# A change to a kernel

A Trainium2 kernel in raw Bass. Each change is traced through the code before it is run; then its result is given, and at the end why.

## The inputs

From the reference program:

~~~python
D_MODEL = 1024
BATCH = 1
SEQ = 512
DEPTH = 1
CTX_LEN = 256
GRID_W = 64
EPS = 1e-6
DN_HEADS = 8
DN_DK = 128
DN_DV = 128
DN_QK = DN_HEADS * DN_DK
DN_V = DN_HEADS * DN_DV
DN_CONV = 3
DN_CHUNK = 64
ATTN_HEADS = 8
ATTN_KV_HEADS = 2
ATTN_GROUP = ATTN_HEADS // ATTN_KV_HEADS
ATTN_DH = 128
ATTN_Q = ATTN_HEADS * ATTN_DH
ATTN_KV = ATTN_KV_HEADS * ATTN_DH
Q_BLOCK = 128
ROPE_THETA = 10000.0
ROPE_FREQS = ATTN_DH // 4
FFN_HIDDEN = 2816
FFN_RES_WEIGHT = 0.5
N_MOD = 9
IN_SIZES = (2 * DN_QK + DN_V, DN_V, 4 * DN_HEADS, ATTN_Q, 2 * ATTN_KV, 2 * D_MODEL)
IN_W = 2 * DN_QK + DN_V + DN_V + 4 * DN_HEADS + ATTN_Q + 2 * ATTN_KV + 2 * D_MODEL
kernel_name = 'hybrid_deltanet_gqa_macaron_prefix_block'
_drawn_inputs = setup_inputs
def setup_inputs(seed: int = 0) -> dict:
    key = jax.random.key(seed)
    ks = jax.random.split(key, 28)
    f32 = jnp.float32
    def nrm(i, shape, std):
        return std * jax.random.normal(ks[i], shape, f32)
    def gain(i, shape):
        return 1.0 + 0.1 * jax.random.normal(ks[i], shape, f32)
    dt = jnp.exp(jax.random.uniform(ks[15], (DEPTH, 2, DN_HEADS), f32, math.log(1e-3), math.log(1e-1)))
    return {
        'x': nrm(0, (BATCH, SEQ, D_MODEL), 1.0),
        'c': nrm(1, (BATCH, D_MODEL), 1.0),
        'ctx': nrm(2, (BATCH, CTX_LEN, D_MODEL), 1.0),
        'c_ctx': nrm(3, (D_MODEL,), 1.0),
        'w_mod': nrm(4, (DEPTH, D_MODEL, N_MOD * D_MODEL), 0.5 * D_MODEL ** -0.5),
        'b_mod': nrm(5, (DEPTH, N_MOD * D_MODEL), 0.01),
        'ffn1_pre': gain(6, (DEPTH, D_MODEL)),
        'ffn1_post': gain(7, (DEPTH, D_MODEL)),
        'ffn1_w_gu': nrm(8, (DEPTH, D_MODEL, 2 * FFN_HIDDEN), D_MODEL ** -0.5),
        'ffn1_w_down': nrm(9, (DEPTH, FFN_HIDDEN, D_MODEL), FFN_HIDDEN ** -0.5),
        'mix_pre': gain(10, (DEPTH, D_MODEL)),
        'mix_post': gain(11, (DEPTH, D_MODEL)),
        'w_in': nrm(12, (DEPTH, D_MODEL, IN_W), D_MODEL ** -0.5),
        'dn_conv': nrm(13, (DEPTH, DN_CONV, 2 * DN_QK + DN_V), DN_CONV ** -0.5),
        'dn_a_log': jnp.log(jax.random.uniform(ks[14], (DEPTH, 2, DN_HEADS), f32, 1.0, 16.0)),
        'dn_dt_bias': dt + jnp.log(-jnp.expm1(-dt)),
        'dn_out_norm': gain(16, (DEPTH, DN_DV)),
        'w_dn_out': nrm(17, (DEPTH, DN_V, D_MODEL), DN_V ** -0.5),
        'attn_q_norm': gain(18, (DEPTH, ATTN_DH)),
        'attn_k_norm': gain(19, (DEPTH, ATTN_DH)),
        'w_attn_out': nrm(20, (DEPTH, ATTN_Q, D_MODEL), ATTN_Q ** -0.5),
        'w_out': nrm(21, (DEPTH, D_MODEL, D_MODEL), D_MODEL ** -0.5),
        'ffn2_pre': gain(22, (DEPTH, D_MODEL)),
        'ffn2_post': gain(23, (DEPTH, D_MODEL)),
        'ffn2_w_gu': nrm(24, (DEPTH, D_MODEL, 2 * FFN_HIDDEN), D_MODEL ** -0.5),
        'ffn2_w_down': nrm(25, (DEPTH, FFN_HIDDEN, D_MODEL), FFN_HIDDEN ** -0.5),
    }
def setup_inputs(seed=0):
    import zlib
    import numpy as np
    out = dict(_drawn_inputs(seed))
    spreads = {}
    factors = {'b_mod': 3.823,
     'ffn1_post': 3.426,
     'attn_q_norm': 8.0,
     'attn_k_norm': 8.0,
     'ffn2_pre': 2.87,
     'ffn2_post': 3.91,
     'dn_out_norm': 3.493}
    for name, (base, spread) in spreads.items():
        noise = np.random.default_rng([zlib.crc32(name.encode()), seed]).standard_normal(out[name].shape)
        drawn = base * np.exp(spread * noise) if base else spread * noise
        out[name] = jnp.asarray(drawn.astype(out[name].dtype))
    for name, factor in factors.items():
        out[name] = (out[name] * factor).astype(out[name].dtype)
    return out
~~~

## The kernel

This version passes the check below. Parts that the changes do not touch are left out, as marked.

~~~python
import numpy as np
import concourse.bass as bass
from concourse import mybir
from concourse.alu_op_type import AluOpType as ALU
from contextlib import ExitStack
ACT = mybir.ActivationFunctionType
AX = mybir.AxisListType
F32 = mybir.dt.float32
F32R = mybir.dt.float32r
BF16 = mybir.dt.bfloat16
I32 = mybir.dt.int32
P = 128
D = 1024
KT = D // P
CTX, SEQ = 256, 512
T = CTX + SEQ
# ... lines 17 to 23 left out
FCH = [8, 8, 6]
# ... lines 25 to 38 left out
MOD_ITERS = {("up", 0): 4, ("down", 0): 2, ("up", 1): 4, ("down", 1): 2, ("up", 2): 2, ("down", 2): 0}
# ... lines 40 to 52 left out
        at = base + j
# ... lines 54 to 58 left out
        self.base, self.it, self.j = base, it, j
    def ahead(self, d):
        return Blk(self.base, self.it, self.j + d)
def build(nc, W, WMOD, XT, VEC, CONV, CA, CB, OUT, XS, GR):
    ctx = ExitStack()
    with ctx:
        base0 = 16512
        def at(name, kb, shape, dt=F32):
            return nc.alloc_sbuf_tensor_at(name, [P] + shape, dt, offset=base0 + int(kb * 1024))
# ... lines 68 to 76 left out
        mod = at("mod", 83.25, [N_MOD, 2])
        drv = at("drv", 84, [6, KT, 2])
        silc = at("silc", 84.5, [KT, 2])
        small = at("small", 84.625, [32])
        gall = at("gall", 85, [H, NG])
        cb = at("cb", 87.5, [14 * P + 2 * SEQ])
        w_mod = at("w_mod", 87.5, [2, KT, P])
        ident, ones, tri_le, tri_ge, swap = (ca[:, i, :] for i in range(5))
        tri2 = ca[:, 2:4, :]
        masks = cb[:, 0:14 * P].rearrange("p (d l m) -> p d l m", d=2, l=LEVELS)
        off_mask, tri_mask = masks[:, 0], masks[:, 1]
        rope_c = cb[:, 14 * P:14 * P + SEQ]
        rope_s = cb[:, 14 * P + SEQ:14 * P + 2 * SEQ]
        X = at("X", 100, [KT, T])
        g_hi = at("g_hi", 124, [8, T], F32R)
        g_lo = at("g_lo", 148, [8, T], F32R)
        Y = at("Y", 172, [KT, T])
        sg = at("sg", 196, [T])
        gt = at("gt", 199, [T])
        w_mod0 = [at("w_mod0", 56, [4, KT * P])] + [at(f"w_mod{4 * i}", 132 + 16 * i, [4, KT * P]) for i in (1, 2, 3)]
        m_part = at("m_part", 203, [4, 2, P])
        m_one = at("m_one", 203, [4, P])
        m0_part = at("m0_part", 196, [len(DVE_MOD0), 2, P])
        y_acc = at("y_acc", 95.5, [T])
        n_sq = at("n_sq", 124, [2, T])
        n_acc = at("n_acc", 130, [T])
# ... lines 103 to 108 stand in the diff
        i_raw = [at(f"i_raw{i}", 147 + 16 * i, [T]) for i in range(2)]
        i_sq = [at(f"i_sq{i}", 150 + 16 * i, [T]) for i in range(2)]
        i_rs = [at(f"i_rs{i}", 153 + 18 * i, [T]) for i in range(2)]
        i_n = [at(f"i_n{i}", 156 + 13 * i, [SEQ]) for i in range(2)]
        a_t1 = at("a_t1", 159, [SEQ])
        a_t2 = at("a_t2", 161, [SEQ])
        a_sw = at("a_sw", 124, [2, SEQ])
        v_raw = [at(f"v_raw{i}", 174 + 3 * i, [T]) for i in range(HKV)]
        a_p = at("a_p", 200, [2, T])
        a_pt = [at("a_pt0", 167, [NCH, SEQ]), at("a_pt1", 184, [NCH, SEQ])]
        a_m = at("a_m", 183, [3, 4])
        ba = at("ba", 184, [T])
        bx = at("bx", 187, [T])
        bt = at("bt", 190, [2, T])
        bg = at("bg", 196, [NCH, 48])
        bgt = at("bgt", 197.25, [3, 96])
        o_dn = at("o_dn", 116, [H, SEQ])
        g_row = at("g_row", 94, [2, NCH, P])
        g_out = at("g_out", 198.5, [P])
        d_l = at("d_l", 132, [2, NCH, P])
        d_t = at("d_t", 138, [2, NCH, P])
        d_r = at("d_r", 144, [2, NCH, P])
        d_q = at("d_q", 150, [2, NCH, P])
        d_s = [at(f"d_s{i}", 156 + 3 * i, [NCH, P]) for i in range(2)]
        d_w = at("d_w", 162, [3, 4, P])
        d_wc = at("d_wc", 162, [2, NCH, P])
# ... lines 135 to 156 left out
        m_a = at("m_a", 196, [SEQ])
        m_b = at("m_b", 198, [SEQ])
        m_s = at("m_s", 94, [2, SEQ])
        y_o = at("y_o", 132, [KT, SEQ])
        ps = ctx.enter_context(nc.psum_tensor("ps", [P, 8, 512], F32))
        S = {}
        def s(name):
            if name not in S:
                S[name] = sem(name)
            return S[name]
# ... lines 167 to 170 left out
        segs_all = [(0, CTX, 0), (CTX, T, 1)]
        segs_x = [(CTX, T, 1)]
# ... lines 173 to 175 left out
        def loop(eng, iters, body, peel=False):
            if iters - peel > 0:
                with eng.Fori(0, iters - peel, 1) as it:
                    body(it)
            if peel:
                body(iters - 1)
# ... lines 182 to 184 left out
        def ffn_parts(b0):
            b, hid = b0, 0
            for c, n in enumerate(FCH):
                yield "up", b, 2 * n, c, hid
                b += 2 * n
                yield "down", b, KT, c, hid
# ... lines 191 to 194 left out
        def _(sp):
            sp.dma_start(vec[:], VEC).then_inc(s("tables_loaded"), 16)
            for i in range(N_MOD0 // 4):
                sp.dma_start(w_mod0[i][:], WMOD[4 * i:4 * i + 4].rearrange("u p n -> p u n")).then_inc(s(f"mod0_loaded{i}"), 16)
                if i == 0:
                    sp.dma_start(X[:], XT.rearrange("(k p) t -> p k t", p=P)).then_inc(s("x_loaded"), 16)
# ... lines 201 to 214 left out
            for k in range(0, KT, 2):
                sp.wait_ge(s("x_new"), 2 * KT + k + 2)
                sp.dma_start(OUT.rearrange("(k p) t -> p k t", p=P)[:, k:k + 2], X[:, k:k + 2, CTX:T]).then_inc(s("stored"), 16)
            sp.wait_ge(s("stored"), 16 * (KT // 2))
        @block.gpsimd
        def _(g):
# ... lines 221 to 225 left out
            g.sem_inc(s("ysq_used"), 1)
# ... lines 227 to 238 left out
            g.dma_start(XS, X[:, :, CTX:T]).then_inc(s("x_spilled"), 16)
# ... lines 240 to 262 left out
            g.tensor_scalar(no_tri[:], tri2, -1.0, -30000.0, ALU.add, ALU.mult).then_inc(s("zeros"), 1)
# ... lines 264 to 301 left out
            g.dma_start(X[:, :, CTX:T], XS).then_inc(s("x_back"), 16)
            g.wait_ge(s("x_back"), 16)
        @block.scalar
        def _(a):
# ... lines 306 to 309 left out
            def step(b):
                a.wait_ge(s("gemm_done"), b.n + 1)
                if not (isinstance(b.n, int) and b.n + 2 >= NBLK):
                    split(b.ahead(2))
            def read_out(b, dst, seg_list, func=ACT.Copy):
                for lo, hi, sg_ in seg_list:
                    last = a.activation(dst(lo, hi), bank(b, sg_), func)
                last.then_inc(psum_read[b.pair], 1)
            def squares(r, src, lo, ready=None):
                q = SQ[r]
                for k in range(KT):
                    if q or k >= 2:
                        a.wait_ge(s("sq_used"), KT * q + k - 1)
                    if ready is not None:
                        a.wait_ge(s("x_new"), ready + k + 1)
                    a.activation(n_sq[:, k % 2, lo:T], src(k), ACT.Square).then_inc(s("sq_ready"), 1)
            def rstd(r, lo):
# ... lines 327 to 330 left out
                segs = segs_all if lo == 0 else segs_x
                for l, h_, sg_ in segs:
                    last = a.activation(n_rs[:, l:h_], ps[:, 4 + sg_, 0:h_ - l], ACT.Ln, bias=eps, scale=1.0 / D)
                last.then_inc(s("ln_ready"), 1)
                a.wait_ge(s("ln_ready"), r + 1)
                a.activation(n_rs[:, lo:T], n_rs[:, lo:T], ACT.Exp, scale=-0.5).then_inc(s("rstd"), 1)
            def pre_norm(r, p, lo):
                if r:
                    squares(r, lambda k: X[:, k, lo:T], lo, KT * (p - 1))
                rstd(r, lo)
                mi = (0, 3, 6)[p]
                for k in range(KT):
# ... lines 343 to 345 left out
                    for l, h_, sg_ in (segs_all if lo == 0 else segs_x):
                        last = a.activation(n_t2[:, k % 2, l:h_], n_t[:, k % 2, l:h_], ACT.Identity,
                                            bias=mod[:, 8 * mi + k, sg_:sg_ + 1], scale=drv[:, 2 * p, k, sg_:sg_ + 1])
                    last.then_inc(s("h_full"), 1)
                    a.wait_ge(s("h_full"), KT * p + k + 1)
                    a.activation(h_hi[:, k, lo:T], n_t2[:, k % 2, lo:T], ACT.Copy).then_inc(s("h_rounded"), 1)
            def ffn(i, b0, seg_list, peel_last):
                lo = seg_list[0][0]
                for kind, b, n, c, hid in ffn_parts(b0):
                    lastpart = peel_last and kind == "down" and c == 2
                    def up(it):
                        for j in range(4):
                            blk = Blk(b, it, j)
                            step(blk)
                            if j % 2 == 0:
                                read_out(blk, lambda l, h_: sg[:, l:h_], seg_list, ACT.Silu)
                            else:
                                a.wait_ge(psum_read[blk.pair], blk.turn + 2)
                                p_ = it * 2 + j // 2
                                a.activation(g_hi[:, bass.ds(p_, 1), lo:T].rearrange("p a n -> p (a n)"), gt[:, lo:T],
                                             ACT.Copy).then_inc(s("g_rounded"), 1)
                    def down(it):
                        for j in range(4):
                            blk = Blk(b, it, j)
                            step(blk)
                            if c == 0:
                                read_out(blk, lambda l, h_: Y[:, bass.ds(it * 4 + j, 1), l:h_].rearrange("p a n -> p (a n)"),
# ... lines 373 to 379 stand in the diff
            a.preload_act_table_set(SILU_SET)
            a.wait_ge(s("small_set"), 1)
            a.wait_ge(s("tables_loaded"), 16)
            a.activation(silc[:], vec[:, V_C:V_C + 2 * KT].rearrange("p (k c) -> p k c", c=2), ACT.Silu).then_inc(s("silc"), 1)
            a.preload_act_table_set(LOG_SET)
            a.wait_ge(s("x_loaded"), 16)
            squares(0, lambda k: X[:, k, :], 0)
            split(Blk(0, 0, 0))
            split(Blk(0, 0, 1))
            pre_norm(0, 0, 0)
            a.preload_act_table_set(SILU_SET)
            ffn(0, B_FFN1, segs_all, False)
            a.preload_act_table_set(LOG_SET)
            all_read(a, B_FFN1 + N_FFN)
            rstd(1, 0)
            pre_norm(2, 1, 0)
            def item_width(i):
                return T if i < HKV else SEQ
            def item_take(i):
                if i >= 2:
                    a.wait_ge(s("at_nrm"), i - 1)
                blk, w = Blk(B_QKV, 0, 1 + i), item_width(i)
                for l, h_, sg_ in (segs_all if w == T else segs_x):
                    o_ = l - (T - w)
                    last = a.activation(i_raw[i % 2][:, o_:o_ + h_ - l], bank(blk, sg_), ACT.Copy)
                last.then_inc(psum_read[blk.pair], 1)
# ... lines 406 to 418 left out
            def gates_take():
                blk = Blk(B_QKV, 0, 0)
                read_out(blk, lambda l, h_: ba[:, l:h_], segs_all)
# ... lines 422 to 450 left out
            for j in range(HKV):
                blk = Blk(B_V, 0, j)
                step(blk)
                read_out(blk, lambda l, h_: v_raw[j][:, l:h_], segs_all)
# ... lines 455 to 505 left out
            def dn_head(h, final):
# ... lines 507 to 544 left out
                def scaled(i):
                    d, c = i // NCH, i % NCH
                    if d < 2:
                        x = a.activation(d_t[:, d, c], d_ktok[:, c], ACT.Identity, scale=hc[:, G_BEG + 6 * d + c:G_BEG + 6 * d + c + 1])
                    else:
                        x = a.activation(d_l[:, 1, c], d_vtok[:, c], ACT.Identity, scale=hc[:, G_BETA + 6 + c:G_BETA + 7 + c])
                    if c == NCH - 1:
                        x.then_inc(s("d_kb" if d < 2 else "d_vb"), 1)
                a.wait_ge(s("d_tokc"), h * 2 + 2)
                for i in range(18):
# ... lines 555 to 557 left out
                    scaled(i)
# ... lines 559 to 586 left out
            def gate(blk, i):
                a.activation(m_s[:, i, :], bank(blk, 1), ACT.Sigmoid).then_inc(psum_read[blk.pair], 1)
            def merged(it):
                a.wait_ge(s("merged"), it + 1)
                a.activation(m_hi[:, bass.ds(it, 1), :].rearrange("p a n -> p (a n)"), m_b[:], ACT.Copy).then_inc(s("m_rounded"), 1)
            round_attention(6, H)
            a.preload_act_table_set(SIGMOID_SET)
            gate(Blk(B_MERGE, 0, 0), 0)
            step(Blk(B_MERGE, 0, 1))
            gate(Blk(B_MERGE, 0, 1), 1)
            a.wait_ge(s("head_done"), H + 1)
            for k in range(H):
                a.activation(odn_hi[:, k], o_dn[:, k], ACT.Copy).then_inc(s("o_rounded"), 1)
            step(Blk(B_MERGE, 0, 2))
            step(Blk(B_MERGE, 0, 3))
            merged(0)
            def merge(it):
                for j in range(4):
                    blk = Blk(B_MERGE, it, j)
                    step(blk)
                    if j < 2:
                        gate(blk, j)
                merged(it)
            with a.Fori(1, KT, 1) as it:
                merge(it)
            def out_proj(it):
# ... lines 613 to 619 stand in the diff
            a.preload_act_table_set(LOG_SET)
            loop(a, KT // 4, out_proj)
            all_read(a, B_OUT + KT)
            rstd(3, CTX)
            pre_norm(4, 2, CTX)
            a.preload_act_table_set(SILU_SET)
            ffn(1, B_FFN2, segs_x, True)
            a.preload_act_table_set(LOG_SET)
            all_read(a, NBLK)
            rstd(5, CTX)
        @block.vector
        def _(v):
            def split(b):
                v.wait_ge(s("w_hi"), b.n + 1)
                v.tensor_tensor(w_lo[:, b.pair], raw[:, b.raw], w_hi[:, b.pair].bitcast(F32), ALU.subtract)\
                 .then_inc(s("w_split"), 1)
            def step(b):
                if not (isinstance(b.n, int) and b.n + 2 >= NBLK):
                    split(b.ahead(2))
            def mod_both(it, u0, j):
                slot, load = j % 2, it * 2 + (u0 // 2 + j // 2)
                v.wait_ge(wmod_loaded[slot], (load + 1) * 16)
                v.wait_ge(s("mod_fold"), load + 1)
                for k in range(KT):
                    for c in range(2):
                        acc = m_part[:, j, c, :]
                        if k == 0:
                            x = v.tensor_scalar(acc, w_mod[:, slot, k, :], silc[:, k, c:c + 1], None, ALU.mult)
                        else:
                            v.wait_ge(s("mod_acc"), it * 56 + (14 * (u0 + j) + 2 * k + c - 1))
                            x = v.scalar_tensor_tensor(acc, w_mod[:, slot, k, :], silc[:, k, c:c + 1], acc, ALU.mult, ALU.add)
# ... lines 651 to 653 left out
            def mod_x(it, u0, j):
# ... lines 655 to 658 left out
                for k in range(KT):
                    acc = m_one[:, j, :]
                    if k == 0:
                        x = v.tensor_scalar(acc, w_mod[:, slot, k, :], silc[:, k, 1:2], None, ALU.mult)
                    else:
                        v.wait_ge(s("mod_acc"), it * 28 + (7 * (n_both + u0 + j) + k))
                        x = v.scalar_tensor_tensor(acc, w_mod[:, slot, k, :], silc[:, k, 1:2], acc, ALU.mult, ALU.add)
# ... lines 666 to 668 left out
            def mod_sums(u0, u1, bank_, c0=0):
                bias = vec[:, V_BMOD + u0:V_BMOD + u1].unsqueeze(2).to_broadcast([P, u1 - u0, 2 - c0])
                return v.tensor_tensor(mod[:, u0:u1, c0:], ps[:, bank_, 2 * u0:2 * u1].rearrange("p (u c) -> p u c", c=2)[:, :, c0:],
                                       bias, ALU.add)
            def derive(i, mi, vcol, add, mul, c0=0):
                gain = vec[:, vcol:vcol + KT].unsqueeze(2).to_broadcast([P, KT, 2 - c0])
                return v.scalar_tensor_tensor(drv[:, i, :, c0:], mod[:, 8 * mi:8 * mi + 8, c0:], add if add else mul, gain,
                                              ALU.add if add else ALU.mult, ALU.mult)
            def sum_squares(r, lo):
                r = SQ[r]
                for k in range(KT):
                    v.wait_ge(s("sq_ready"), KT * r + k + 1)
                    if k == 0:
                        if r:
                            v.wait_ge(s("sq_used"), KT * r)
                        v.tensor_copy(n_acc[:, lo:T], n_sq[:, 0, lo:T]).then_inc(s("sq_used"), 1)
                    else:
                        v.wait_ge(s("sq_used"), KT * r + k)
                        v.tensor_tensor(n_acc[:, lo:T], n_acc[:, lo:T], n_sq[:, k % 2, lo:T], ALU.add).then_inc(s("sq_used"), 1)
            def pre_norm(r, p, lo):
                v.wait_ge(s("rstd"), r + 1)
                def low(k):
                    v.wait_ge(s("h_rounded"), KT * p + k + 1)
                    v.tensor_tensor(h_lo[:, k, lo:T], n_t2[:, k % 2, lo:T], h_hi[:, k, lo:T].bitcast(F32), ALU.subtract)\
                     .then_inc(s("h_ready"), 1)
                for k in range(KT):
                    if k >= 2:
                        v.wait_ge(s("h_full"), KT * p + k - 1)
                    v.tensor_tensor(n_t[:, k % 2, lo:T], X[:, k, lo:T], n_rs[:, lo:T], ALU.mult).then_inc(s("nrm_ready"), 1)
                    if k:
                        low(k - 1)
                low(KT - 1)
# ... lines 701 to 713 stand in the diff
            def mod_tables():
                v.wait_ge(s("mod_fold"), (N_BOTH - N_MOD0) // 2 + (N_MOD - N_BOTH) // 4 + 2)
                mod_sums(N_MOD0, N_BOTH, 6)
                mod_sums(N_BOTH, N_MOD, 6, 1).then_inc(s("mod_out"), 1)
                v.wait_ge(s("mod_out"), 2)
                derive(1, 2, V_POST1, None, 0.5)
                derive(2, 4, V_PREM, 1.0, None)
                derive(3, 5, V_POSTM, None, 1.0, 1)
                derive(4, 7, V_PRE2, 1.0, None, 1)
                derive(5, 8, V_POST2, None, 0.5, 1).then_inc(s("drv"), 1)
            def ffn(i, b0, seg_list, peel_last, mod_from=None):
                lo = seg_list[0][0]
                u0 = mod_from
                pairs = i * HID
                ys = 2 * KT * i
                for kind, b, n, c, hid in ffn_parts(b0):
                    lastpart = peel_last and kind == "down" and c == 2
                    def up(it, b=b, c=c, hid=hid, u0=u0):
                        for j in range(4):
                            blk = Blk(b, it, j)
                            if j % 2 == 0:
                                step(blk)
                            else:
                                v.wait_ge(s("gemm_done"), blk.n + 1)
                                v.wait_ge(psum_read[1 - blk.pair], blk.ahead(-1).turn + 2)
                                v.wait_ge(s("g_ready"), it * 2 + (pairs + hid + j // 2 + 1))
                                for l, h_, sg_ in seg_list:
                                    last = v.tensor_tensor(gt[:, l:h_], sg[:, l:h_], bank(blk, sg_), ALU.mult)
                                last.then_inc(psum_read[blk.pair], 1)
                                step(blk)
                                p_ = it * 2 + j // 2
                                v.wait_ge(s("g_rounded"), it * 2 + (pairs + hid + j // 2 + 1))
                                v.tensor_tensor(g_lo[:, bass.ds(p_, 1), lo:T].rearrange("p a n -> p (a n)"), gt[:, lo:T],
                                                g_hi[:, bass.ds(p_, 1), lo:T].rearrange("p a n -> p (a n)").bitcast(F32),
                                                ALU.subtract).then_inc(s("g_ready"), 1)
                            if u0 is not None and not (c == 2 and isinstance(it, int)):
                                (mod_x if c else mod_both)(it, u0, j)
                            if u0 is not None and c == 2 and isinstance(it, int) and j == 2:
                                mod_tables()
                    def down(it, b=b, c=c, u0=u0):
                        for j in range(4):
                            blk = Blk(b, it, j)
                            step(blk)
                            if c:
                                v.wait_ge(s("gemm_done"), blk.n + 1)
                                yk = Y[:, bass.ds(it * 4 + j, 1), :].rearrange("p a n -> p (a n)")
                                for l, h_, sg_ in seg_list:
                                    last = v.tensor_tensor(yk[:, l:h_], yk[:, l:h_], bank(blk, sg_), ALU.add)
# ... lines 762 to 777 stand in the diff
            zero, one, eps, eps_q = (small[:, i:i + 1] for i in range(4))
            v.memset(zero, 0.0)
            v.memset(one, 1.0)
            v.memset(eps, EPS)
            v.memset(eps_q, EPS * DH).then_inc(s("small_set"), 1)
            v.sem_inc(s("mod_fold"), 1)
            v.memset(m_part[:, 2], 0.0).then_inc(s("mod_part"), 1)
            v.memset(m_part[:, 3], 0.0).then_inc(s("mod_part"), 1)
            sum_squares(0, 0)
            v.wait_ge(s("silc"), 1)
            for i, u in enumerate(DVE_MOD0):
                v.wait_ge(s(f"mod0_loaded{u // 4}"), 16)
                for k in range(KT):
                    for c in range(2):
                        acc, w = m0_part[:, i, c, :], w_mod0[u // 4][:, u % 4, P * k:P * k + P]
                        if k == 0:
                            x = v.tensor_scalar(acc, w, silc[:, k, c:c + 1], None, ALU.mult)
                        else:
                            v.wait_ge(s("mod0_acc"), 14 * i + 2 * k + c - 1)
                            x = v.scalar_tensor_tensor(acc, w, silc[:, k, c:c + 1], acc, ALU.mult, ALU.add)
                        if k < KT - 1:
                            x.then_inc(s("mod0_acc"), 1)
                x.then_inc(s("mod0_part"), 1)
            v.wait_ge(s("tables_loaded"), 16)
            v.wait_ge(s("mod_mm"), N_MOD0)
            mod_sums(0, N_MOD0, 7).then_inc(s("mod_out"), 1)
            v.wait_ge(s("mod_out"), 1)
            derive(0, 1, V_PRE1, 1.0, None).then_inc(s("drv"), 1)
            split(Blk(0, 0, 0))
            split(Blk(0, 0, 1))
            v.wait_ge(s("drv"), 1)
            pre_norm(0, 0, 0)
            ffn(0, B_FFN1, segs_all, False, 0)
            v.wait_ge(s("drv"), 2)
# ... lines 812 to 825 left out
            def item_rotate(i):
# ... lines 827 to 836 left out
                v.tensor_tensor(dst, a_t1[:], a_t2[:], ALU.add).then_inc(s("at_rot"), 1)
            def gates_abs():
# ... lines 839 to 841 left out
                v.tensor_scalar(ba[32:48, :], ba[32:48, :], vec[32:48, V_DT:V_DT + 1], None, ALU.add).then_inc(s("ba_abs"), 1)
# ... lines 843 to 846 left out
                v.tensor_scalar(bx[0:16, :], bt[0:16, 0, :], 1.0, None, ALU.add)
            def gates_softplus():
                v.wait_ge(s("ba_e"), 4)
                v.scalar_tensor_tensor(bt[32:48, 1, :], ba[32:48, :], 0.0, bt[32:48, 0, :], ALU.max, ALU.add)\
# ... lines 851 to 931 left out
            def conv(h, j, blk):
# ... lines 933 to 941 left out
                v.scalar_tensor_tensor(c, d_up[:, lo + 1:lo + 1 + n], tap[1], c, ALU.mult, ALU.add).then_inc(s("tap"), 1)
                v.wait_ge(s("tap"), h * 6 + (2 * j + 2))
                v.scalar_tensor_tensor(c, d_up[:, lo + 2:lo + 2 + n], tap[2], c, ALU.mult, ALU.add).then_inc(s("conv"), 1)
                if j:
                    step(blk)
            def decays(h):
                for d in range(2):
# ... lines 949 to 954 left out
                    v.scalar_tensor_tensor(d_r[:, d, 0:NC_X], d_q[:, d, NC_CTX:], 0.0,
                                           no_tri[:, d, :].unsqueeze(1).to_broadcast([P, NC_X, P]), ALU.max, ALU.add)\
                     .then_inc(s("d_mn"), 1)
            def dn_head(h, final):
# ... lines 959 to 977 left out
                for gr in range(3):
# ... lines 979 to 982 left out
                    v.tensor_tensor(x, x, ident.unsqueeze(1).to_broadcast([P, 2, P]), ALU.add).then_inc(s("t_set"), 1)
# ... lines 984 to 1011 left out
                def new_state(t):
                    for d in range(2):
# ... lines 1014 to 1017 left out
                        else:
                            v.scalar_tensor_tensor(d_st[:, d], d_st[:, d], hc[:, G_DCY + 6 * d + c:G_DCY + 6 * d + c + 1],
                                                   ps[:, 6 + d, 0:P], ALU.mult, ALU.add).then_inc(s("sc_st"), 1)
# ... lines 1021 to 1037 left out
                v.tensor_tensor(d_o[:], d_o[:], ps[:, 2, :], ALU.add).then_inc(s("od_sum"), 1)
# ... lines 1039 to 1064 left out
                v.tensor_tensor(dst[:], bank(blk, 1), m_s[:, i, :], ALU.mult).then_inc(psum_read[blk.pair], 1)
            def merged(it):
                v.wait_ge(psum_read[Blk(B_MERGE, it, 3).pair], Blk(B_MERGE, it, 3).turn + 2)
                v.tensor_tensor(m_b[:], m_a[:], m_b[:], ALU.add).then_inc(s("merged"), 1)
                v.wait_ge(s("m_rounded"), it + 1)
                v.tensor_tensor(m_lo[:, bass.ds(it, 1), :].rearrange("p a n -> p (a n)"), m_b[:],
                                m_hi[:, bass.ds(it, 1), :].rearrange("p a n -> p (a n)").bitcast(F32), ALU.subtract)\
                 .then_inc(s("m_ready"), 1)
            split_attention(6, H)
            step(Blk(B_MERGE, 0, 1))
            for k in range(H):
                v.wait_ge(s("o_rounded"), H + k + 1)
                v.tensor_tensor(odn_lo[:, k], o_dn[:, k], odn_hi[:, k].bitcast(F32), ALU.subtract).then_inc(s("o_split"), 1)
            gated(Blk(B_MERGE, 0, 2), m_b, 0)
            step(Blk(B_MERGE, 0, 2))
            gated(Blk(B_MERGE, 0, 3), m_a, 1)
            step(Blk(B_MERGE, 0, 3))
            merged(0)
            def merge(it):
                for j in range(4):
                    blk = Blk(B_MERGE, it, j)
                    if j >= 2:
                        gated(blk, (m_b, m_a)[j - 2], j - 2)
                    step(blk)
                merged(it)
            with v.Fori(1, KT, 1) as it:
                merge(it)
# ... lines 1092 to 1102 stand in the diff
            ffn(1, B_FFN2, segs_x, True)
            post_norm(5, 2, CTX)
        @block.tensor
        def _(pe):
            def mm(out, lhsT, rhs, start=True, stop=True):
                return pe.matmul(out, lhsT, rhs, start=start, stop=stop)
            def add(out, lhsT, rhs):
                return pe.matmul(out, lhsT, rhs, start=False, stop=True, skip_group_check=True)
            def gemm(b, hi, lo, seg_list, kt=KT, off=0, ready=None):
                pe.wait_ge(s("w_split"), b.n + 1)
                pe.wait_ge(psum_read[b.pair], b.turn + 1)
                for k in range(kt):
                    if ready is not None:
                        pe.wait_ge(ready[0], ready[1] + k + 1)
                    for i, (w, x) in enumerate(((w_hi, hi), (w_hi, lo), (w_lo, hi))):
                        for l, h_, sg_ in seg_list:
                            last = mm(bank(b, sg_), w[:, b.pair, k, :], x[:, k, l - off:h_ - off],
                                      k == 0 and i == 0, k == kt - 1 and i == 2)
                last.then_inc(s("gemm_done"), 1)
            def gemm_pair(b0, hi, lo, seg_list, ready):
                for k in range(KT + 1):
                    for b, kk in ((b0, k), (b0.ahead(1), k - 1)):
                        if not 0 <= kk < KT:
                            continue
                        if kk == 0:
                            pe.wait_ge(s("w_split"), b.n + 1)
                            pe.wait_ge(psum_read[b.pair], b.turn + 1)
                        if b is b0:
                            pe.wait_ge(ready[0], ready[1] + k + 1)
                        for i, (w, x) in enumerate(((w_hi, hi), (w_hi, lo), (w_lo, hi))):
                            for l, h_, sg_ in seg_list:
                                last = mm(bank(b, sg_), w[:, b.pair, kk, :], x[:, kk, l:h_], kk == 0 and i == 0, kk == KT - 1 and i == 2)
                        if kk == KT - 1:
                            last.then_inc(s("gemm_done"), 1)
            def fold(lhsT, n, c):
                col = 2 * (N_MOD0 + n[1]) + c
                at_ = slice(8 * n[0] + col, 8 * n[0] + col + 1) if isinstance(n[0], int) else bass.ds(n[0] * 8 + col, 1)
                return mm(ps[:, 6, at_], lhsT, ones[:, 0:1])
            def fold_both(it, u0, j):
                pe.wait_ge(s("mod_part"), it * 4 + (u0 + j + 1))
                d = -2 if j == 1 else 0
                for i in range(2):
                    for c in range(2):
                        last = fold(m_part[:, d % 4 + i, c, :], (it, u0 + d + i), c)
                last.then_inc(s("mod_fold"), 1)
            def fold_x(it, u0):
                pe.wait_ge(s("mod_part"), it * 4 + (u0 + 2))
                for i in range(4):
                    last = fold(m_one[:, i, :], (it, u0 - 4 + i), 1)
                last.then_inc(s("mod_fold"), 1)
            def sum_squares(r, lo):
                r = SQ[r]
                for k in range(KT):
                    pe.wait_ge(s("sq_ready"), KT * r + k + 1)
                    for l, h_, sg_ in (segs_all if lo == 0 else segs_x):
                        last = mm(ps[:, 4 + sg_, 0:h_ - l], ones, n_sq[:, k % 2, l:h_], k == 0, k == KT - 1)
# ... lines 1159 to 1171 stand in the diff
                pairs = i * HID
                for kind, b, n, c, hid in ffn_parts(b0):
                    if kind == "up":
                        def body(it, b=b, u0=u0, c=c):
                            first = c == 0 and isinstance(it, int)
                            if first:
                                gemm_pair(Blk(b, it, 0), h_hi, h_lo, seg_list, (s("h_ready"), 2 * KT * i))
                            for j in range(4):
                                if not first or j >= 2:
                                    gemm(Blk(b, it, j), h_hi, h_lo, seg_list)
                                if u0 is not None and c == 0 and j % 2:
                                    fold_both(it, u0, j)
                                if u0 is not None and c == 1 and j == 0 and isinstance(it, int):
                                    fold_both(it, u0, 1)
                                elif u0 is not None and c and j == 0:
                                    fold_x(it, u0)
                    else:
                        def body(it, b=b, u0=u0, c=c, hid=hid):
                            for j in range(4):
                                gemm(Blk(b, it, j), g_hi, g_lo, seg_list, FCH[c],
                                     ready=(s("g_ready"), pairs + hid + 1) if j == 0 else None)
                                if u0 is not None and c == 0 and j % 2:
                                    fold_both(it, u0, j)
                                if u0 is not None and c == 1 and j == 0:
                                    fold_x(it, u0)
                    if kind == "up" and (c == 0 or u0 is not None and c == 1):
# ... lines 1198 to 1200 left out
                    else:
                        loop(pe, n // 4, body)
                    if u0 is not None:
                        u0 += 4 * MOD_ITERS[kind, c]
            pe.wait_ge(s("silc"), 1)
            for u in range(N_MOD0):
# ... lines 1207 to 1209 left out
                for k in range(KT):
                    last = mm(ps[:, 7, 2 * u:2 * u + 2], w_mod0[u // 4][:, u % 4, P * k:P * k + P], silc[:, k, :],
# ... lines 1212 to 1215 left out
            for i, u in enumerate(DVE_MOD0):
                pe.wait_ge(s("mod0_part"), i + 1)
                for c in range(2):
                    last = mm(ps[:, 7, 2 * u + c:2 * u + c + 1], m0_part[:, i, c, :], ones[:, 0:1])
                last.then_inc(s("mod_mm"), 1)
            ffn(0, B_FFN1, segs_all, 0)
            sum_partitions(1, 0)
            sum_squares(2, 0)
            def item_sum(i):
# ... lines 1225 to 1227 left out
                if i < HKV:
                    mm(ps[:, 4, 0:CTX], ones, i_sq[i % 2][:, 0:CTX])
                    mm(ps[:, 5, :], ones, i_sq[i % 2][:, CTX:T]).then_inc(s("at_ss"), 1)
                else:
                    mm(ps[:, 4 + i % 2, :], ones, i_sq[i % 2][:, 0:SEQ]).then_inc(s("at_ss"), 1)
# ... lines 1233 to 1237 left out
            def gates_sums():
                pe.wait_ge(s("ba_bg"), 1)
                mm(ps[:, 6, 288:336], tri_le, bg[:, :, 32:40])
                mm(ps[:, 6, 336:384], tri_ge, bg[:, :, 40:48])
                mm(ps[:, 6, 384:480], ones, bg[:, :, 32:48]).then_inc(s("ba_sum"), 1)
# ... lines 1243 to 1253 left out
            gemm_pair(Blk(B_QKV, 0, 0), h_hi, h_lo, segs_all, (s("h_ready"), KT))
            for m in range(N_ITEM + 3):
                if m >= 2:
                    gemm(Blk(B_QKV, 0, m), h_hi, h_lo, segs_all if m <= HKV or m > N_ITEM else segs_x)
# ... lines 1258 to 1265 left out
            def scores(i):
# ... lines 1267 to 1269 left out
                for k in range(2):
                    last = mm(ps[:, 4 + 2 * (i % 2) + k, 0:384], o_at[:, n, P * t:P * t + P],
                              a_kt[:, n // 4, 384 * k:384 * k + 384])
                last.then_inc(s("at_s"), 1)
            def weigh(i):
# ... lines 1275 to 1278 left out
                for c in range(NCH):
                    last = mm(ps[:, 2 + n % 2, P * t:P * t + P], a_v[:, c, n // 4], a_pt[n % 2][:, c, P * t:P * t + P],
# ... lines 1281 to 1307 left out
            def merge_gemm(it, j):
                hi, lo, off = ((h_hi, h_lo, 0), (h_hi, h_lo, 0), (oat_hi, oat_lo, CTX), (odn_hi, odn_lo, CTX))[j]
                gemm(Blk(B_MERGE, it, j), hi, lo, segs_x, off=off, ready=(s("o_split"), H * (j - 2)) if j >= 2 else None)
            def dn_gemm(h, j):
                gemm(Blk(B_DN, h, j), h_hi, h_lo, segs_x if j in (0, 3, 4) else segs_all)
            def dn_head(h, final):
# ... lines 1314 to 1317 left out
                mm(ps[:, 4, :], ones, d_sq[:, 0:SEQ])
                mm(ps[:, 5, 0:CTX], ones, d_sq[:, SEQ:SEQ + CTX])
                mm(ps[:, 6, :], ones, d_sq[:, SEQ + CTX:]).then_inc(s("d_ss"), 1)
# ... lines 1321 to 1328 left out
                for c in range(NCH):
                    kc = d_c[:, 1, off[c]:off[c] + P]
                    last = mm(ps[:, 4 + c // 3, P * (c % 3):P * (c % 3) + P], kc, kc)
# ... lines 1332 to 1335 left out
                for c in range(NC_X):
                    last = mm(ps[:, 6, P * c:P * c + P], d_c[:, 1, off[c + NC_CTX]:off[c + NC_CTX] + P],
# ... lines 1338 to 1344 left out
                for gr in range(3):
                    last = mm(ps[:, TRB[gr], 0:2 * P], zeros[:], no_tri[:].rearrange("p d n -> p (d n)"))
# ... lines 1347 to 1358 left out
                def mid(i):
# ... lines 1360 to 1365 left out
                    for k in range(2):
                        last = mm(ps[:, 2 + i % 2, P * k:P * k + P], d_s[lv % 2][:, 2 * gr + k], d_w[:, gr, 2 + k])
                    last.then_inc(s("sv_q"), 1)
                def grow(i):
                    lv, gr = i // 3 + 1, i % 3
                    pe.wait_ge(s("sv_qc"), h * 18 + (i + 1))
                    for k in range(2):
                        q_, w_ = d_q[:, 0, 2 * gr + k], d_w[:, gr, k]
                        last = add(ps[:, TRB[gr], P * (2 + k):P * (3 + k)], w_, q_)
                        if lv < LEVELS - 1:
                            last = add(ps[:, TRB[gr], P * k:P * k + P], q_, w_)
# ... lines 1377 to 1385 left out
                def solved(gr):
                    pe.wait_ge(s("sv_r"), h * 3 + gr + 1)
                    for d in range(2):
                        for k in range(2):
                            c, o_ = 2 * gr + k, P * (2 * d + k)
                            mm(ps[:, UB[gr], o_:o_ + P], d_r[:, d, c], d_l[:, d, c])
                    for d in range(2):
                        for k in range(2):
                            c, o_ = 2 * gr + k, P * (2 * d + k)
                            last = mm(ps[:, WB[gr], o_:o_ + P], d_t[:, d, c], d_r[:, d, c])
                    last.then_inc(s("uw"), 1)
                def from_state(t):
                    for d in range(2):
                        pe.wait_ge(s("sc_st"), h * 10 + 2 * (t - 1) + d + 1)
                        mm(ps[:, d, 0:P], d_wc[:, d, ORDER[d][t]], d_st[:, d]).then_inc(s("sc_w"), 1)
                    for d in range(2):
                        c = ORDER[d][t]
                        if c >= NC_CTX:
                            mm(ps[:, 2 + d, P * (c - NC_CTX):P * (c - NC_CTX) + P], d_st[:, d], d_qd[:, d, c - NC_CTX], True, False)
                def from_values(t):
                    vn = [d_vn[:, d] if t else d_q[:, d, ORDER[d][t]] for d in range(2)]
                    for d in range(2):
                        if t:
                            pe.wait_ge(s("sc_v"), h * 10 + 2 * (t - 1) + d + 1)
                        if t < NCH - 1:
                            mm(ps[:, 6 + d, 0:P], d_kd[:, d, ORDER[d][t]], vn[d]).then_inc(s("sc_s"), 1)
                    for d in range(2):
                        c = ORDER[d][t]
                        if c >= NC_CTX:
                            mm(ps[:, 2 + d, P * (c - NC_CTX):P * (c - NC_CTX) + P], vn[d], d_at[:, d, c - NC_CTX], False, True)\
# ... lines 1416 to 1438 left out
                mm(ps[:, 7, :], ones, d_sq[:, 0:SEQ]).then_inc(s("od_ss"), 1)
# ... lines 1440 to 1452 left out
            def out_proj(it):
                for j in range(4):
                    gemm(Blk(B_OUT, it, j), m_hi, m_lo, segs_x, off=CTX, ready=(s("m_ready"), 0) if j == 0 else None)
            loop(pe, KT // 4, out_proj)
            sum_partitions(3, CTX)
            sum_squares(4, CTX)
            ffn(1, B_FFN2, segs_x)
            sum_partitions(5, CTX)
ORDER = [list(range(NCH)), list(range(NC_CTX))[::-1] + list(range(NC_CTX, NCH))[::-1]]
def _constants():
# ... lines 1463 to 1467 left out
    ca = np.stack([eye, np.ones((P, P), np.float32), lower.T.astype(np.float32), lower.astype(np.float32), swap], 1)
# ... lines 1469 to 1492 left out
def _ffn_blocks(w_gu, w_down):
    gu = _tiles(w_gu)
    out, hid = [], 0
    for n in FCH:
# ... lines 1497 to 1525 left out
def kernel(**inputs):
# ... lines 1527 to 1530 left out
    args = [nc.dram_tensor(k, a.shape, F32, kind="ExternalInput").ap() for k, a in arrays.items()]
    out = nc.dram_tensor("out", [D, SEQ], F32, kind="ExternalOutput").ap()
    spill = nc.dram_tensor("x_spill", [P, KT, SEQ], F32, kind="Internal").ap()
    rows = nc.dram_tensor("g_rows", [H, 2 * NCH, P], F32, kind="Internal").ap()
# ... lines 1535 to 1537 left out
~~~

## The check

Each version is built for the chip and then run in the instruction-level simulator with its race detector on. The run must end, and the outputs must be finite and agree with the reference within bounds. A version can fail by a data race, a semaphore race, a deadlock, NaN or inf, wrong values, a read of memory that it has not written, or a refusal by the build. The simulator fills memory that was never written with NaN and refuses most reads of bytes that still belong to an earlier tile.

## Change 1, to the kernel above

~~~diff
--- before.py
+++ after.py
@@ -103,6 +103,7 @@
         n_rs = at("n_rs", 133, [T])
         n_t = at("n_t", 136, [2, T])
         n_t2 = at("n_t2", 142, [2, T])
+        n_y = at("n_y", 136, [4, T])
         o_at = at("o_at", 100, [H, SEQ])
         a_kt = at("a_kt", 132, [HKV, T])
         a_v = at("a_v", 138, [NCH, HKV, P])
@@ -373,7 +374,7 @@
                                          seg_list)
                             if c == len(FCH) - 1:
                                 a.wait_ge(psum_read[blk.pair], blk.turn + 2)
-                                a.wait_ge(s("ysq_used"), it * 4 + (18 * i + j + 1))
+                                a.wait_ge(s("ysq_used"), it * 4 + (16 * i + j + 1))
                                 a.activation((sg, gt)[j % 2][:, lo:T], Y[:, bass.ds(it * 4 + j, 1), lo:T].rearrange("p a n -> p (a n)"),
                                              ACT.Square).then_inc(s("ysq"), 1)
                     loop(a, n // 4, up if kind == "up" else down, lastpart)
@@ -613,7 +614,7 @@
                 for j in range(4):
                     blk = Blk(B_OUT, it, j)
                     step(blk)
-                    a.wait_ge(s("ysq_used"), it * 4 + (9 + j + 1))
+                    a.wait_ge(s("ysq_used"), it * 4 + (8 + j + 1))
                     a.activation((m_a, m_b)[j % 2][:], bank(blk, 1), ACT.Square).then_inc(s("ysq"), 1)
                     read_out(blk, lambda l, h_: Y[:, bass.ds(it * 4 + j, 1), l:h_].rearrange("p a n -> p (a n)"), segs_x)
             a.wait_ge(s("gemm_done"), B_OUT)
@@ -701,13 +702,17 @@
             def post_norm(r, p, lo):
                 v.wait_ge(s("rstd"), r + 1)
                 v.wait_ge(s("h_ready"), KT * (p + 1))
+                def scaled(k):
+                    if k >= 4:
+                        v.wait_ge(s("x_new"), KT * p + k - 3)
+                    v.tensor_tensor(n_y[:, k % 4, lo:T], Y[:, k, lo:T], n_rs[:, lo:T], ALU.mult).then_inc(s("yn"), 1)
+                scaled(0)
                 for k in range(KT):
-                    if k >= 2:
-                        v.wait_ge(s("x_new"), KT * p + k - 1)
-                    v.tensor_tensor(n_t[:, k % 2, lo:T], Y[:, k, lo:T], n_rs[:, lo:T], ALU.mult).then_inc(s("yn"), 1)
+                    if k + 1 < KT:
+                        scaled(k + 1)
                     v.wait_ge(s("yn"), KT * p + k + 1)
                     for l, h_, sg_ in (segs_all if lo == 0 else segs_x):
-                        last = v.scalar_tensor_tensor(X[:, k, l:h_], n_t[:, k % 2, l:h_], drv[:, 2 * p + 1, k, sg_:sg_ + 1],
+                        last = v.scalar_tensor_tensor(X[:, k, l:h_], n_y[:, k % 4, l:h_], drv[:, 2 * p + 1, k, sg_:sg_ + 1],
                                                       X[:, k, l:h_], ALU.mult, ALU.add)
                     last.then_inc(s("x_new"), 1)
                 v.wait_ge(s("x_new"), KT * (p + 1))
@@ -762,16 +767,16 @@
                                 last.then_inc(psum_read[blk.pair], 1)
                             if u0 is not None and c < 2:
                                 (mod_x if c else mod_both)(it, u0, j)
-                            if c == len(FCH) - 1:
+                            if c == len(FCH) - 1 and not (isinstance(it, int) and j == 3):
                                 v.wait_ge(s("ysq"), it * 4 + (2 * KT * i + j + 1))
-                                v.wait_ge(s("ysq_used"), it * 4 + (18 * i + j + 2))
+                                v.wait_ge(s("ysq_used"), it * 4 + (16 * i + j + 2))
                                 v.tensor_tensor(y_acc[:, lo:T], y_acc[:, lo:T], (sg, gt)[j % 2][:, lo:T], ALU.add)\
                                  .then_inc(s("ysq_used"), 1)
                     if kind == "down" and c == len(FCH) - 1:
                         v.memset(y_acc[:], 0.0).then_inc(s("ysq_used"), 1)
                     if kind == "down" and c:
                         all_read(v, b - 2 * FCH[c])
-                    loop(v, n // 4, up if kind == "up" else down, lastpart or u0 is not None and kind == "up" and c == 2)
+                    loop(v, n // 4, up if kind == "up" else down, c == 2)
                     if u0 is not None:
                         u0 += 4 * MOD_ITERS[kind, c]
                 all_read(v, b0 + N_FFN)
@@ -1092,11 +1097,12 @@
             def out_proj(it):
                 for j in range(4):
                     step(Blk(B_OUT, it, j))
-                    v.wait_ge(s("ysq"), it * 4 + (KT + j + 1))
-                    v.wait_ge(s("ysq_used"), it * 4 + (9 + j + 2))
-                    v.tensor_tensor(y_acc[:, CTX:T], y_acc[:, CTX:T], (m_a, m_b)[j % 2][:], ALU.add).then_inc(s("ysq_used"), 1)
+                    if not (isinstance(it, int) and j == 3):
+                        v.wait_ge(s("ysq"), it * 4 + (KT + j + 1))
+                        v.wait_ge(s("ysq_used"), it * 4 + (8 + j + 2))
+                        v.tensor_tensor(y_acc[:, CTX:T], y_acc[:, CTX:T], (m_a, m_b)[j % 2][:], ALU.add).then_inc(s("ysq_used"), 1)
             v.memset(y_acc[:], 0.0).then_inc(s("ysq_used"), 1)
-            loop(v, KT // 4, out_proj)
+            loop(v, KT // 4, out_proj, True)
             v.wait_ge(s("x_back"), 16)
             post_norm(3, 1, CTX)
             pre_norm(4, 2, CTX)
@@ -1159,13 +1165,18 @@
                     last.then_inc(s("sq_used"), 1)
             def sum_partitions(r, lo):
                 if r in SQ:
-                    acc = n_acc
+                    acc, last_sq = n_acc, None
                     pe.wait_ge(s("sq_used"), KT * (SQ[r] + 1))
                 else:
-                    acc = y_acc
-                    pe.wait_ge(s("ysq_used"), 9 * (r + 1) // 2 + 1)
-                for l, h_, sg_ in (segs_all if lo == 0 else segs_x):
-                    last = mm(ps[:, 4 + sg_, 0:h_ - l], ones, acc[:, l:h_])
+                    acc, last_sq = y_acc, m_b[:] if r == 3 else gt[:, lo:T]
+                    pe.wait_ge(s("ysq_used"), 8 * (r + 1) // 2 + 1)
+                segs = segs_all if lo == 0 else segs_x
+                for l, h_, sg_ in segs:
+                    last = mm(ps[:, 4 + sg_, 0:h_ - l], ones, acc[:, l:h_], True, last_sq is None)
+                if last_sq is not None:
+                    pe.wait_ge(s("ysq"), KT * (r + 1) // 2)
+                    for l, h_, sg_ in segs:
+                        last = mm(ps[:, 4 + sg_, 0:h_ - l], ones, last_sq[:, l - lo:h_ - lo], False, True)
                 last.then_inc(s("ss_ready"), 1)
             def ffn(i, b0, seg_list, mod_from=None):
                 u0 = mod_from
~~~

### Trace

1. Hunks, in order.
- H1: new `n_y` at 136 KiB, [4, T] fp32, 12 KiB, bytes 136–148 KiB, over `n_t` (136–142) and `n_t2` (142–148).
- H2: ACT `down` wait on `ysq_used`, base 18i becomes 16i.
- H3: ACT `out_proj` wait, base 9 becomes 8.
- H4: DVE `post_norm` writes `n_y[k % 4]` one step ahead; `yn`, `x_new` waits.
- H5: DVE `down` skips the add when `it` is an int and j == 3; base 16i; peel becomes `c == 2`.
- H6: DVE `out_proj` skips the last add, base 8, peeled.
- H7: PE `sum_partitions` waits `8*(r+1)//2+1`, then accumulates `gt` or `m_b` into banks 4/5 after a `ysq` wait.

2. Peeling. `loop` with peel runs `Fori(0, iters-1)` and then `body(iters-1)` with an int. Down parts have n = 8, so two trips: trip 0 is a register, trip 1 an int, and only k = 7 is skipped. New peels: FFN1 down c=2, FFN2 up c=2 and `out_proj`. `mod_tables()` needs `u0 is not None`, false in FFN2. In FFN1 down c=2, `mod_*` needs `c < 2`. ACT's peel of FFN1 down is unchanged and its waits depend only on `it*4+j`. The DVE step for block constants near NBLK is as before, since FFN2 down c=2 was already peeled by `lastpart`.

3. `ysq_used` count. Pool adds 1 at the start. Each phase adds one memset plus 7 adds, 8 in all. Values: FFN1 memset 2, add k gives k+3, last (k=6) 9. Out-proj memset 10, add k gives 11+k, end 17. FFN2 memset 18, add k gives 19+k, end 25.
- DVE add k waits base+k+2: FFN1 k=0 waits 2 (memset), k=6 waits 8 (add 5). Out-proj k=0 waits 10, k=6 waits 16. FFN2 k=0 waits 18, k=6 waits 24. Each names the previous writer of `y_acc`.
- ACT square k waits base+k+1: FFN1 k=2 waits 3 (add 0, same buffer `sg`), k=7 waits 8 (add 5, `gt`). Out-proj k=0 waits 9, k=1 waits 10, k=7 waits 15 (add 5 gives 16?). Recount: out-proj add k gives 11+k−0 with memset at 10, so add 0 gives 11; ACT k waits 8+k+1 = 9+k, k=2 waits 11 (add 0), k=7 waits 16 (add 5). The figure 15 was an arithmetic slip; the counts agree. FFN2 k=2 waits 19 (add 0), k=7 waits 24 (add 5).
- PE waits 8*(r+1)//2+1: r=1 gives 9, r=3 gives 17, r=5 gives 25, the end of each phase.
All increments after Pool's come from DVE, chained by these waits, and every wait value is reached.

4. New PE read of the last square. `ysq` counts 8 per phase; PE waits 8*(r+1)//2 = 8, 16, 24, the k=7 square. k=7 has j=3, j%2=1, so the buffer is `gt` in the FFNs and `m_b` in out-proj, matching `last_sq`. Slices: r=1, `gt[:, 0:T]`, segments 0:256 and 256:768; r=3, `m_b` 0:512; r=5, `gt[:, 256:768]` sliced 0:512. ACT wrote exactly those ranges under those names. fp32 SBUF operands, as with `y_acc`.

5. Accumulation. The first matmul has start True, stop False; the second start False, stop True, one group per bank (4 for CTX, 5 for x). Segments sit in different banks, so no start clears another open group's bits; the Trainium skill's PSUM page warns of that only within one bank and quadrant. No other PE instruction lies between. ACT reads the banks in `rstd`, whose head is left out; `ss_ready` is still raised by the last matmul.

6. Can a later write hit `gt`/`m_b` before PE has read them? `gt` is 199–202 KiB, `m_b` 198–200. After r=1, users of these bytes (`a_p` 200, `bgt` 197.25, `g_out` 198.5) belong to the mixer, which follows `gemm_pair` on `h_ready`, itself behind `rstd` 1 and 2. After r=3, the next writers are ACT Silu into `sg` (196–199, overlapping `m_b`) and DVE into `gt` in FFN2 up; ACT has passed `rstd(3)` and DVE has waited `rstd` ≥ 4 and ≥ 5 by then. Both chains run through `ss_ready`, raised on completion of the reading matmul. After r=5 nothing writes them. Pool's mixer writes are left out.

7. Dropped waits. The skipped k=7 add took with it DVE's wait on `ysq` 8 and `ysq_used`. Does the next `y_acc` memset lose order? The out-proj memset follows DVE's `rstd` waits, which follow PE's read of `y_acc`; the FFN2 memset likewise follows `rstd` ≥ 5. DVE's `post_norm` reads `Y[7]` after `rstd` ≥ r+1. In out-proj ACT issues the square and then `read_out` of `Y[7]`; PE now waits only on the square, but ACT runs `all_read(a, B_OUT + KT)` before `rstd(3)`, which covers the `psum_read` increment carried by that copy. In FFN1, `Y[7]` is written by DVE, ACT waits `psum_read` ≥ turn+2 before squaring, and `all_read(v, b0 + N_FFN)` stands at the end.

8. `post_norm` by hand, p=0. Order: scaled 0, scaled 1, wait `yn` 1, update X0; scaled 2, wait `yn` 2, X1; k=3: scaled 4 waits `x_new` ≥ 1, slot 0 released by X0's update; k=6: scaled 7 waits `x_new` ≥ 4, slot 3 read by X3; k=7: wait `yn` 8. `x_new` ≥ KT*p+k−3 is raised by instructions already issued, so no self-deadlock. `yn` still totals 8 per call. Each slot is written under the name `n_y` in lo:T before it is read.

9. `n_y` slots 2 and 3 overlay `n_t2`, new ground for `post_norm`. Prior readers of `n_t2`: DVE `low` (`h_ready`) and ACT's copy to `h_hi`. `v.wait_ge(s("h_ready"), KT*(p+1))` covers all of both for pre-norm p. Next writer: ACT `n_t2[k % 2]` in the following `pre_norm`, after `rstd(r+1)`, which needs squares waiting `x_new` ≥ ready+8, the last reader of `n_y`. DVE's `n_t` writes follow `wait_ge(x_new, KT*(p+1))`. ACT rewrites `n_t2` before each read of it.

10. Other tenants of 142–148 KiB. `i_raw0` starts at 147 and `a_v` at 138: mixer only, after `h_ready`. `g_hi` is 124–148: PE's last down gemm precedes `sum_partitions` and `rstd`; the Trainium skill's TensorE page states matmuls complete in program order. For r=3, `m_hi`/`m_lo` addresses are left out, but PE's out-proj gemms finish before `rstd(3)`. `n_rs` (133–136) and `n_sq`/`n_acc` (124–133) end below 136. `n_y` ends at 148, where `g_lo` begins.

11. Forecast. Counts, slices and accumulation flags line up in every phase, and no certain fault was found. The riskiest new accesses are the `n_y` writes over `n_t2`, closed by `wait_ge(s("h_ready"), KT*(p+1))` and the `rstd` chain, and PE's read of `gt`/`m_b`, closed by the `ysq` wait and `ss_ready`. The remaining risk is a race through left-out lines. The version is expected to pass.

Verdict before the run: it passes the check (chance of passing: 85 in 100).

### Result

The version deadlocked.

~~~text
DeadlockException: Deadlock detected!
simulate(): machine quiescent with 9 timeline(s) still parked — deadlock:
  Core 0: DVE waits for an instruction of its own.
  The program has branches, so an instruction said to be still to come may never run.
  Core 0: DVE is stuck at I-3848 (TensorTensor, kernel.py:773): ysq_used (Sem122) is 5 and must be >= 6. DVE I-3848 (TensorTensor, kernel.py:773) would add 1, but DVE is stuck at it; 16 more instructions would add to it.
  Core 0: PL is stuck at I-259 (DMACopy, kernel.py:238): ss_ready (Sem124) is 1 and must be >= 2. PE I-7532 (Matmult, kernel.py:1114) would add 1, but comes 42 instructions after I-7488, where PE is stuck; 2 more instructions would add to it.
  Core 0: PE is stuck at I-7488 (EventSemaphore, just before kernel.py:1114): w_split (Sem116) is 67 and must be >= 68. DVE I-3850 (TensorTensor, kernel.py:635) would add 1, but comes 1 instruction after I-3848, where DVE is stuck; 69 more instructions would add to it.
  Core 0: SP is stuck at I-10991 (FusedRegOps, just before kernel.py:209): w_split (Sem116) is 67 and must be >= 68. DVE I-3850 (TensorTensor, kernel.py:635) would add 1, but comes 1 instruction after I-3848, where DVE is stuck; 69 more instructions would add to it.
  Core 0: ACT is stuck at I-867 (RegisterAlu, just before kernel.py:378): psum_r
~~~

## Trying a fix

The DVE line shows `ysq_used` at 5 where the add at I-3848 needs 6. In FFN1 the Pool's increment gives 1, the memset 2, and adds k = 0, 1, 2 give 3, 4, 5. Add k waits for k + 2, so the stuck add is k = 4, and add 3 never ran. The `w_split` value 67 agrees: block 64, the first of trip 1, has made its split. So the skip `isinstance(it, int) and j == 3` also fired in trip 0. Likely the one-trip `Fori(0, 1, 1)` hands its body a plain 0, against step 2 of the trace. Of the parked engines, PE, SP and the Pool wait behind DVE; the ACT line is cut. A repair must skip only k = 7. Testing the index does that with either kind of `it` and keeps every base. `out_proj`, also two trips, has the same slip.

~~~diff
--- before.py
+++ after.py
@@ -768,5 +768,5 @@
                             if u0 is not None and c < 2:
                                 (mod_x if c else mod_both)(it, u0, j)
-                            if c == len(FCH) - 1 and not (isinstance(it, int) and j == 3):
+                            if c == len(FCH) - 1 and not (isinstance(it, int) and it * 4 + j == KT - 1):
                                 v.wait_ge(s("ysq"), it * 4 + (2 * KT * i + j + 1))
                                 v.wait_ge(s("ysq_used"), it * 4 + (16 * i + j + 2))
@@ -1098,5 +1098,5 @@
                 for j in range(4):
                     step(Blk(B_OUT, it, j))
-                    if not (isinstance(it, int) and j == 3):
+                    if not (isinstance(it, int) and it * 4 + j == KT - 1):
                         v.wait_ge(s("ysq"), it * 4 + (KT + j + 1))
                         v.wait_ge(s("ysq_used"), it * 4 + (8 + j + 2))
~~~

With an int 0 the test compares 3 with 7, so add 3 runs and raises `ysq_used` to 6; only k = 7 is left to PE. Seven adds and a memset per phase then reach 9, 17 and 25, which PE waits for. No tile or count is added. The risk is a second fault behind the deadlock, in PE's reads of `gt` and `m_b` or in `n_y` over bytes used by left-out lines; the printed waits cover these, so passing is likely. Chance of passing: 88 in 100.

The patched version passed the check.

The run confirms the cause and cures the fault: the patched version, not run on a chip, makes every add but k = 7, and PE takes that square alone. No order is added and no part of the change is given up. The `out_proj` hunk passed with the other but was not tested alone. No printed line shows what `Fori` hands over, but the patch alters the program only where `it` is an int other than 1, so the two results show that trip 0 had an int.

## Why change 1 failed

The rule: a test on the type of `it` marks the last trip only where the earlier trips hand over something other than an int.

Before the change no add into `y_acc` stood behind such a guard: every trip of `down` and `out_proj` made all its adds, whatever the kind of `it`.

A chip would hang too (not run): the Trainium skill's Debugging Trainium Hangs names unsatisfiable semaphore waits as a cause.

The trace in hindsight. Step 2 went wrong: "trip 0 is a register, trip 1 an int, and only k = 7 is skipped." It assumed that `Fori` always yields a register, and did not weigh that `iters - peel` is 1 here, while the new guard tests only the type of `it`. The kernel before the change already had the same one-trip loop in FFN2 `down` through `lastpart`; there `step` also tests a value, `b.n + 2 >= NBLK`. The DVE's type-only tests in `up` at `c == 2` sat on n = 12, so on `Fori(0, 2, 1)`.

Step 3 inherits the error: "one memset plus 7 adds" was 6 adds as built, so "every wait value is reached" is false. Step 7 considered only the dropped k = 7 add and missed k = 3. Step 11 repeats the error in "Counts, slices and accumulation flags line up in every phase". The `post_norm` order in steps 8 and 9 was not at fault, and the patched version keeps it.

To carry over. When a change uses `isinstance(it, int)` to mean "the peeled last trip", compute the trip count left to `Fori`; if it is 1, recount the semaphores with that trip's index as an int as well, and check that the guard tests the index's value.
